# A change to a kernel

A Trainium2 kernel in raw Bass. Each change is traced through the code before it is run; then its result is given, and at the end why.

## The inputs

From the reference program:

~~~python
D_MODEL = 1024
BATCH = 1
SEQ = 512
DEPTH = 1
DEC_BATCH = 8
DEC_SEQ = 4
PAST_LEN = 2048
PAGE_SIZE = 128
HEAD_DIM = 64
H_SB = 8
H_DIL = 8
D_SB = H_SB * HEAD_DIM
D_DIL = H_DIL * HEAD_DIM
DIL_CONFIGS = ((128, 1), (512, 4), (2048, 16))
DIL_SPAN = 128
WIN_MAX = 2048
Q_BLOCK = 128
ROPE_THETA = 10000.0
SB_BIAS_INIT = -6.0
PEER_HEADS = 8
PEER_NKEYS = 128
PEER_N = PEER_NKEYS * PEER_NKEYS
PEER_DKEY = 256
PEER_TOPK = 16
PEER_TOKEN_BLOCK = 256
DN_ALPHA = (2.0 * DEPTH) ** 0.25
DN_BETA = (8.0 * DEPTH) ** -0.25
LN_EPS = 1e-5
kernel_name = 'hybrid_stickbreak_dilated_peer_step'
_drawn_inputs = setup_inputs
def setup_inputs(seed: int = 0) -> dict:
    key = jax.random.key(seed)
    ks = jax.random.split(key, 20)
    n_pages = PAST_LEN // PAGE_SIZE
    n_used = DEC_BATCH * n_pages
    n_pool = n_used + n_used // 4
    page_table = jax.random.permutation(ks[0], n_pool)[:n_used].reshape(DEC_BATCH, n_pages).astype(jnp.int32)
    n_buf = min(WIN_MAX, PAST_LEN)
    d_in = 3 * D_SB + 3 * D_DIL
    col_scale = jnp.concatenate([jnp.ones((2 * D_SB,)), jnp.full((D_SB,), DN_BETA),
                                 jnp.ones((2 * D_DIL,)), jnp.full((D_DIL,), DN_BETA)])
    w_in = jax.random.normal(ks[1], (D_MODEL, d_in), jnp.float32) * (D_MODEL ** -0.5) * col_scale[None, :]
    w_out = jax.random.normal(ks[2], (D_SB + D_DIL, D_MODEL), jnp.float32) * ((D_SB + D_DIL) ** -0.5) * DN_BETA
    return {
        'x_prompt': jax.random.normal(ks[3], (BATCH, SEQ, D_MODEL), jnp.float32),
        'x_sample': jax.random.normal(ks[4], (DEC_BATCH, DEC_SEQ, D_MODEL), jnp.float32),
        'cache_k_sb': jax.random.normal(ks[5], (n_pool, PAGE_SIZE, H_SB, HEAD_DIM), jnp.float32),
        'cache_v_sb': jax.random.normal(ks[6], (n_pool, PAGE_SIZE, H_SB, HEAD_DIM), jnp.float32) * DN_BETA,
        'page_table': page_table,
        'state_k_win': jax.random.normal(ks[7], (DEC_BATCH, n_buf, H_DIL, HEAD_DIM), jnp.float32),
        'state_v_win': jax.random.normal(ks[8], (DEC_BATCH, n_buf, H_DIL, HEAD_DIM), jnp.float32) * DN_BETA,
        'w_in': w_in,
        'w_out': w_out,
        'sb_logit_bias': SB_BIAS_INIT + 0.1 * jax.random.normal(ks[17], (H_SB,), jnp.float32),
        'ln1_g': 1.0 + 0.02 * jax.random.normal(ks[9], (D_MODEL,), jnp.float32),
        'ln1_b': 0.02 * jax.random.normal(ks[10], (D_MODEL,), jnp.float32),
        'peer_wq': jax.random.normal(ks[11], (D_MODEL, PEER_HEADS * PEER_DKEY), jnp.float32) * (D_MODEL ** -0.5),
        'peer_subkeys': jax.random.normal(ks[12], (2, PEER_NKEYS, PEER_DKEY // 2), jnp.float32) * ((PEER_DKEY // 2) ** -0.5),
        'peer_u': jax.random.normal(ks[13], (PEER_N, D_MODEL), jnp.float32) * (D_MODEL ** -0.5),
        'peer_v': jax.random.normal(ks[14], (PEER_N, D_MODEL), jnp.float32) * DN_BETA,
        'ln2_g': 1.0 + 0.02 * jax.random.normal(ks[15], (D_MODEL,), jnp.float32),
        'ln2_b': 0.02 * jax.random.normal(ks[16], (D_MODEL,), jnp.float32),
    }
def setup_inputs(seed=0):
    import zlib
    import numpy as np
    out = dict(_drawn_inputs(seed))
    spreads = {}
    factors = {'sb_logit_bias': 8.0, 'ln2_g': 2.86, 'ln2_b': 2.857}
    for name, (base, spread) in spreads.items():
        noise = np.random.default_rng([zlib.crc32(name.encode()), seed]).standard_normal(out[name].shape)
        drawn = base * np.exp(spread * noise) if base else spread * noise
        out[name] = jnp.asarray(drawn.astype(out[name].dtype))
    for name, factor in factors.items():
        out[name] = (out[name] * factor).astype(out[name].dtype)
    return out
~~~

## The kernel

This version passes the check below. Parts that the changes do not touch are left out, as marked.

~~~python
from contextlib import ExitStack
import numpy as np
import concourse.bass as bass
from concourse import mybir
F32 = mybir.dt.float32
F32R = mybir.dt.float32r
I32 = mybir.dt.int32
U32 = mybir.dt.uint32
ALU = mybir.AluOpType
ACT = mybir.ActivationFunctionType
AX_X = mybir.AxisListType.X
P = 128
# ... lines 13 to 15 left out
DB, DT = 8, 4
NS = DB * DT
# ... lines 18 to 20 left out
H, HD = 8, 64
DH = H * HD
NPAIR = H // 2
# ... lines 24 to 37 left out
SCALE = HD ** -0.5
# ... lines 39 to 41 left out
LOWEST = -3.0e38
# ... lines 43 to 45 left out
SET = 4
# ... lines 47 to 49 left out
NEAR = 4
FAR = 3
NW = NEAR + FAR
# ... lines 53 to 105 left out
class Steps:
    def __init__(self, eng, sem):
        self.eng, self.sem, self.base, self.n = eng, sem, 0, 0
    def do(self, ins):
        ins.then_inc(self.sem, 1)
        self.n += 1
    def wait(self, back=0):
        self.eng.wait_ge(self.sem, self.base + (self.n - back))
    def link(self, ins):
        self.do(ins)
        self.wait()
# ... lines 117 to 119 left out
    def leave(self, turns):
        assert self.n - self.start == self.per_turn, (self.n - self.start, self.per_turn)
        self.base, self.n = 0, self.start + turns * self.per_turn
def build(nc, x_prompt, x_sample, cache_k_sb, cache_v_sb, page_table, state_k_win, state_v_win,
# ... lines 124 to 127 left out
    with ExitStack() as ctx:
# ... lines 129 to 142 left out
        def sem(name):
            name = AGAIN.get(name, name)
            if name not in made:
                made[name] = ctx.enter_context(nc.semaphore(name))
            return made[name]
# ... lines 148 to 150 left out
        def open_era(name, cols):
            era.close()
# ... lines 153 to 164 left out
        def bank(b, n=1):
            return psum[:, b * BANK:(b + n) * BANK]
# ... lines 167 to 177 left out
        k_s = {k: take(NPAIR * NS).rearrange("p (c s) -> p c s", c=NPAIR) for k in ("sb", "dil")}
        q_wide = take(NPAIR * DB * NS).rearrange("p (c b n) -> p c b n", c=NPAIR, b=DB)
# ... lines 180 to 184 left out
        k_t = {k: take(NPAIR * N).rearrange("p (c n) -> p c n", c=NPAIR) for k in ("sb", "dil")}
# ... lines 186 to 188 left out
        def end_stage(eng):
            name = eng.engine
            stage[name] = stage.get(name, 0) + 1
            eng.drain().then_inc(over, 1)
            eng.wait_ge(over, 5 * stage[name])
# ... lines 194 to 197 left out
        def await_cleared(eng):
            eng.wait_ge(sem("cleared"), 1)
# ... lines 200 to 203 left out
        def own_steps(eng, name):
            if name not in steps:
                steps[name] = Steps(eng, sem(f"{name}_step"))
# ... lines 207 to 246 left out
        def _(pool):
            def rows_out(tile, prompt, sample, name, ready, value):
# ... lines 249 to 252 left out
                else:
                    for b in range(DB):
# ... lines 255 to 257 left out
            pages = "b t p h d -> p (b t) (h d)"
            rows_out(staged[1], k_sb_prompt.rearrange(pages), k_sb_sample.rearrange("b t h d -> (b t) (h d)"),
# ... lines 260 to 262 left out
            rows_out(v_n["sb"], v_sb_prompt.rearrange(pages), v_sb_sample.rearrange("b t h d -> (b t) (h d)"),
# ... lines 264 to 267 left out
            pool.wait_ge(sem("k_dil_out"), (1 + DB) * 16)
        @part("pe")
        def _(pe):
# ... lines 271 to 284 left out
            def turn(c, tiles):
                if c < 2:
                    pe.wait_ge(sem("proj_copied"), 10 * c + 10)
                else:
                    pe.wait_ge(sem("roped"), c - 1)
                for t in tiles:
                    v = 5 * c + t
                    if v >= 4:
                        pe.wait_ge(sem("qk_copied_dve"), v - 3)
                        if (v - 4) // 5 % 2 == 0:
                            pe.wait_ge(sem("q_copied_act"), 5 * ((v - 4) // 10) + (v - 4) % 5 + 1)
                    r = rows_of(t)
                    for pair in range(NPAIR):
                        last = pe.transpose(bank(4 + v % 4)[:, pair * P:pair * P + r],
                                            staged[c % 2][0:r, t, pair * P:(pair + 1) * P], ident[0:r, 0:r])
                    last.then_inc(sem("qk_ready"), 1)
# ... lines 301 to 320 left out
        def _(act):
            for t in range(NT):
                r = rows_of(t)
                for half in range(2):
                    u = 2 * t + half
                    act.wait_ge(sem("x_t_ready"), u + 1)
                    act.activation(x_r[:, 0, 4 * half:4 * half + 4, t * P:t * P + r],
                                   bank(u % 4).rearrange("p (k n) -> p k n", k=4)[:, :, 0:r], ACT.Copy)\
                        .then_inc(sem("x_high"), 1)
            act.wait_ge(sem("staged_cleared"), 7)
            def w_high(g):
                if g < NG_IN:
                    for e in range(2):
# ... lines 334 to 336 left out
                        act.activation(w_in_r[g % 2][:, 0, 4 * e:4 * e + 4, :], w_sb[e], ACT.Copy).then_inc(sem("w_high"), 1)
            def q_copy(c):
                kind = GROUPS[c].split("_")[1]
                for t in range(NT):
# ... lines 341 to 343 left out
                    src = bank(4 + v % 4).rearrange("p (c n) -> p c n", c=NPAIR)[0:64, :, 0:r]
                    act.activation(q_z[kind].rearrange("p (c e) n -> p c e n", e=2)[0:64, :, 0, t * P:t * P + r],
                                   src, ACT.Copy).then_inc(sem("q_copied_act"), 1)
            w_high(0)
            w_high(1)
            for c in range(len(GROUPS)):
# ... lines 350 to 355 left out
                for g in (2 * c, 2 * c + 1):
                    for t in range(NT):
                        u = NT * g + t
                        act.wait_ge(sem("proj_ready"), u + 1)
                        act.activation(proj_out(c, g % 2, t), bank(u % 4)[0:rows_of(t), 0:WC], ACT.Copy)\
# ... lines 361 to 365 left out
        def _(dve):
# ... lines 367 to 374 left out
            def qk_copy(c):
                kind = GROUPS[c].split("_")[1]
                for t in range(NT):
# ... lines 378 to 380 left out
                    src = bank(4 + v % 4).rearrange("p (c n) -> p c n", c=NPAIR)[:, :, 0:r]
# ... lines 382 to 387 left out
            def rope(c):
# ... lines 389 to 394 left out
                st.do(dve.tensor_tensor(ta, x1, cos, ALU.mult))
                st.link(dve.tensor_tensor(tb, x2, sin, ALU.mult))
                st.do(dve.tensor_tensor(rope_a, rope_a, rope_b, ALU.subtract))
                st.link(dve.tensor_tensor(x1, x1, sin, ALU.mult))
                st.link(dve.tensor_tensor(tb, x2, cos, ALU.mult))
                st.link(dve.tensor_tensor(x2, x1, tb, ALU.add))
# ... lines 401 to 429 left out
            st.link(dve.memset(q_wide, 0.0))
            dve.wait_ge(sem("sample_apart"), 4)
            for pair in range(NPAIR):
# ... lines 433 to 441 left out
        work_era.close()
# ... lines 443 to 460 left out
        def _(pool):
            pool.wait_ge(sem("v_sb_out"), 2 * 16)
            pool.wait_ge(sem("v_dil_out"), (1 + DB) * 16)
# ... lines 464 to 505 left out
        def _(act):
            st = own_steps(act, "act")
            def log_part(h):
# ... lines 509 to 512 left out
                st.link(act.activation(e, sb_z[h % 3], ACT.Abs))
                st.link(act.activation(e, e, ACT.Exp, scale=-1.0))
                act.activation(e, e, ACT.Ln, bias=1.0).then_inc(sem("sb_log"), 1)
            def out(h):
                act.wait_ge(sem("sb_out"), h + 1)
                act.activation(o_nat[:, :, h * HD:(h + 1) * HD],
                               bank(6 + h % 2)[:, 0:KB * HD].rearrange("p (t d) -> p t d", t=KB), ACT.Copy)\
                    .then_inc(sem("sb_out_copied"), 1)
            log_part(0)
            for h in range(H):
# ... lines 523 to 525 left out
                act.activation(sb_z[h % 3], sb_z[h % 3], ACT.Exp).then_inc(sem("sb_weights"), 1)
# ... lines 527 to 597 left out
        def _(act):
            def exps(h):
                act.wait_ge(sem("dl_neg"), h + 1)
                for qb in range(KB):
                    a = PT_AT[qb] * P
                    x = dl_p[h % 2][:, a:a + (qb + 1) * P]
                    act.activation(x, x, ACT.Exp, bias=dl_neg[h % 2][:, qb:qb + 1],
                                   accum_out=dl_sum[h % 2][:, qb:qb + 1]).then_inc(sem("dl_exp"), 1)
            exps(0)
            for h in range(H):
# ... lines 608 to 612 left out
                act.activation(dl_t[h % 2], bank(4, 3)[:, 0:WIDE], ACT.Copy).then_inc(sem("dl_turned"), 1)
        @part("dve")
        def _(dve):
            dve.wait_ge(sem("counts_in"), 2 * 16)
            def logits(h):
# ... lines 618 to 620 left out
                for qb in range(KB):
                    a, w = PT_AT[qb] * P, (qb + 1) * P
                    dve.tensor_tensor_reduce(out=dl_p[h % 2][:, a:a + w], in0=bank(qb)[:, 0:w], in1=counts[:, qb, 0:w],
                                             scale=SCALE, scalar=LOWEST, op0=ALU.add, op1=ALU.max,
# ... lines 625 to 627 left out
            def scale(h):
# ... lines 629 to 635 left out
            for h in range(H):
# ... lines 637 to 642 left out
                if h >= 1:
                    scale(h - 1)
            scale(H - 1)
# ... lines 646 to 658 left out
        def _(act):
            for u in range(8):
                t, half = u // 2, u % 2
                act.wait_ge(sem("o_t_ready"), u + 1)
                act.activation(o_t[:, 4 * half:4 * half + 4, t * P:(t + 1) * P],
                               bank(u % 4).rearrange("p (c n) -> p c n", c=4), ACT.Copy).then_inc(sem("o_t_copied"), 1)
        for engine in programs:
            programs[engine].append(end_stage)
# ... lines 667 to 674 stand in the diff
        take_in(work_era, "sample", ALL_COLUMNS - SAMPLE - SAMPLE_R - KD * D)
        parts_tensor = work_era.enter_context(nc.sbuf_tensor("sample_parts", [P, SAMPLE_R], F32R))
        at_r = [0]
        def take_s(cols):
# ... lines 679 to 682 left out
        ss_e = take(SW)
        ss_p, ss_c = take(SW + HT), take(SW + HT)
        ss_z = take(SW + HT)
        new_z, new_e, new_p = (take(DB * HT) for _ in range(3))
        mask_sb = take(DB * HT)
        k_turned = [take(DH).rearrange("p (c n) -> p c n", c=NPAIR) for _ in range(2)]
        pv_rows = take(DH)
        PV_N = 2 * HT + 8
        pv_cols = take(NPAIR * PV_N)
        v_parts = [take_s(2 * DH).rearrange("p (x c) -> p x c", x=2) for _ in range(V_PARTS)]
        v_new_r = take_s(2 * DH).rearrange("p (x c) -> p x c", x=2)
        vw = take(NW * DH).rearrange("p (m c) -> p m c", m=NW)
        q_b = take(NPAIR * HT).rearrange("p (c n) -> p c n", c=NPAIR)
        dw_p = take(WK + NS)
        dw_t = take((NW + 1) * HT).rearrange("p (m n) -> p m n", m=NW + 1)
        dw_rows = take(DH)
        window_sb = take(WK)
        fresh_sb = take(DB * NS)
        dw_max, dw_top, dw_sum, dw_inv = (small[0:HT, 128 + 4 * i:129 + 4 * i] for i in range(4))
        dw_max2 = small[0:HT, 129:130]
        wo_tensor = work_era.enter_context(nc.sbuf_tensor("w_out_sb", [P, KD * D], F32))
        wo_sb = wo_tensor[:, :].rearrange("p (k n) -> p k n", k=KD)
        kw = wo_tensor[:, 0:NW * DH].rearrange("p (m c) -> p m c", m=NW)
        kw_t = wo_tensor[:, NW * DH:2 * NW * DH].rearrange("p (c n) -> p c n", c=NPAIR)
        near_rows = [a.rearrange("b (m p) h d -> b p m (h d)", p=P) for a in (state_k_win, state_v_win)]
        far_rows = [a.rearrange("b (m g s) h d -> b m g s (h d)", g=32, s=16) for a in (state_k_win, state_v_win)]
        w_r = take_s(2 * (SW + HT)).rearrange("p (j x n) -> p j x n", j=PAGES + 1, x=2)
        z_pages = ss_z.rearrange("p (j n) -> p j n", j=PAGES + 1)
        cache_k = cache_k_sb.rearrange("g p h d -> g p (h d)")
        cache_v = cache_v_sb.rearrange("g p h d -> g p (h d)")
        def by_b(a):
# ... lines 714 to 731 stand in the diff
                for m in range(FAR):
                    sp.dma_start(to[:, NEAR + m, :], far_rows[x][bass.ds(b, 1), m, :, 0:DT, :]
                                 .rearrange("o g s c -> (o g) s c")).then_inc(sem(name), 16)
            def window_keys(b):
                sp.wait_ge(sem("kw_turned"), b + 1)
                window(b, 0, kw, "kw_in")
            def window_values(b):
                sp.wait_ge(sem("dw_out"), b + 1)
                window(b, 1, vw, "vw_in")
# ... lines 741 to 750 left out
            def turn(b, pages, before):
                for s in range(PAGES):
                    if s < PAGES - K_SLOTS and pages:
                        keys(b, K_SLOTS + s)
                    if s >= PAGES - K_SLOTS and pages and not (isinstance(b, int) and b == DB - 1):
                        keys(b + 1, s - (PAGES - K_SLOTS))
                    if before:
                        for j in range(V_SLOTS) if s == 0 else values_at(s + 1):
# ... lines 759 to 778 stand in the diff
            turn(DB - 1, True, True)
            turn(DB, False, True)
        @part("pe")
        def _(pe):
# ... lines 783 to 786 left out
            pe.drain().then_inc(sem("kw_turned"), 1)
            pe.drain().then_inc(sem("dw_out"), 1)
            pe.drain().then_inc(sem("dw_scores"), 1)
            out = by_b(bank(6)[0:NS, 0:DB * HT])
            for pair in range(NPAIR):
# ... lines 792 to 797 left out
            pe.matmul(bank(7)[:, 0:DB * HT], lhsT=tri, rhs=new_p, start=True, stop=True).then_inc(sem("new_sums"), 1)
            def turn_page(b, j):
                pe.wait_ge(sem(f"k_page_{j % K_SLOTS}"), 32 * b + 16 * (j // K_SLOTS) + 16)
                pe.wait_ge(sem("page_copied"), PAGES * b + j + 1)
                for pair in range(NPAIR):
# ... lines 803 to 805 left out
            def score(b, j):
                if j == 0:
                    pe.wait_ge(sem("seq_logits"), 2 * b + 1)
                pe.wait_ge(sem("page_copied"), PAGES * b + j + 3)
                for pair in range(NPAIR):
                    c = j * HT + pair * 8
                    last = pe.matmul(bank(2)[:, c:c + 8].rearrange("p (e t) -> p e t", e=2), lhsT=k_turned[j % 2][:, pair, :],
# ... lines 813 to 819 stand in the diff
            def weigh(b, j):
                if j == 0:
                    pe.wait_ge(sem("weights_low"), b + 1)
                    pe.wait_ge(sem("seq_rows"), b + 1)
# ... lines 824 to 828 left out
                for x in range(2):
                    last = pe.matmul(bank(5)[0:2 * HT, :], lhsT=w_r[:, j].rearrange("p x n -> p (x n)"), rhs=v[:, x, :],
                                     start=(j == 0 and x == 0), stop=(j == PAGES and x == 1))
                last.then_inc(sem("values_used" if j < PAGES else "seq_out"), 1)
# ... lines 833 to 838 stand in the diff
            def turn_keys(b, m):
                if m == 0:
                    pe.wait_ge(sem("kw_in"), 64 * b + 64)
                    pe.wait_ge(sem("dw_rows"), b + 1)
                else:
                    pe.wait_ge(sem(f"kw_copied_{(m - 1) % 2}"), (4 - (m - 1) % 2) * b + (m - 1) // 2 + 1)
                for pair in range(NPAIR):
                    last = pe.transpose(bank(3)[:, pair * P:(pair + 1) * P], kw[:, m, pair * P:(pair + 1) * P], ident)
                last.then_inc(sem("kw_turned" if m == NW - 1 else "kw_turn"), 1)
            def window_scores(b, ranges):
                if ranges[0][0] == 0:
                    pe.wait_ge(sem("kw_copied_0"), 4 * b + 4)
                    pe.wait_ge(sem("kw_copied_1"), 3 * b + 3)
                    pe.wait_ge(sem("q_b_ready"), b + 1)
                    pe.wait_ge(sem("dw_turned"), b + 1)
                for a, w in ranges:
                    for pair in range(NPAIR):
                        rhs = kw_t[:, pair, a:a + w] if a < WK else k_s["dil"][:, pair, :]
                        last = pe.matmul(bank(6, 2)[0:HT, a:a + w], lhsT=q_b[:, pair, :], rhs=rhs,
                                         start=(pair == 0), stop=(pair == NPAIR - 1))
                if ranges[-1][0] == WK:
                    last.then_inc(sem("dw_scores"), 1)
            def turn_weights(b):
                pe.wait_ge(sem("dw_scaled"), b + 1)
                for m in range(NW + 1):
                    w = P if m < NW else NS
                    last = pe.transpose(bank(6, 2)[0:w, m * P:(m + 1) * P], dw_p[:, m * P:m * P + w], ident)
                last.then_inc(sem("dw_turn"), 1)
            def weigh_window(b, ms):
# ... lines 868 to 870 left out
                for m in ms:
                    v = vw[:, m, :] if m < NW else v_n["dil"][:, 4, :]
                    last = pe.matmul(bank(3)[0:HT, :], lhsT=dw_t[:, m, :], rhs=v, start=(m == 0), stop=(m == NW))
                if ms[-1] == NW:
# ... lines 875 to 903 stand in the diff
                        for j in values_at(s):
                            weigh(b - 1, j)
                if before:
                    weigh(b - 1, PAGES)
                if pages:
                    score(b, PAGES - 1)
                if before:
                    turn_out(b - 1)
            over_sequences(pe, turn)
        @part("pool")
        def _(pool):
            with pool.Fori(0, DB) as b:
                pool.wait_ge(sem("dw_scores"), b + 1)
# ... lines 917 to 919 left out
        def _(act):
            st = own_steps(act, "act")
            act.drain().then_inc(sem("page_copied"), 2)
            act.activation(v_new_r[:, 0, :], v_n["sb"][:, 4, :], ACT.Copy).then_inc(sem("new_v_high"), 1)
            act.wait_ge(sem("new_logits"), 1)
            st.link(act.activation(new_e[0:NS], new_z[0:NS], ACT.Abs))
            st.link(act.activation(new_e[0:NS], new_e[0:NS], ACT.Exp, scale=-1.0))
# ... lines 927 to 932 stand in the diff
                        act.wait_ge(sem("page_scored"), PAGES * b + s + 1)
# ... lines 934 to 961 stand in the diff
                        st.do(act.activation(ss_z[:, 0:SW], ss_z[:, 0:SW], ACT.Exp))
                        act.wait_ge(sem("seq_out"), b)
                        st.wait()
                        act.activation(w_r[:, :, 0, :], z_pages, ACT.Copy)\
                            .then_inc(sem("weights_high"), 1)
                    for j in values_at(s + 1):
                        act.wait_ge(sem("values_used"), PAGES * (b - 1) + j + 1)
                        act.wait_ge(sem(f"v_page_{j % V_SLOTS}"), 16 * PAGES // V_SLOTS * (b - 1) + 16 * (j // V_SLOTS) + 16)
                        act.activation(v_parts[j % V_PARTS][:, 0], v_page[j % V_SLOTS], ACT.Copy).then_inc(sem("page_v_high"), 1)
            over_sequences(act, turn, st, 3)
        @part("dve")
        def _(dve):
            st = own_steps(dve, "dve")
            st.link(dve.tensor_copy(bias_ht, bias.rearrange("p (h o) -> p h o", o=1).to_broadcast([P, H, DT])))
            st.do(dve.memset(new_z, 0.0))
            st.do(dve.memset(new_p, 0.0))
            flat_bias = small[:, 8:40]
            st.do(dve.memset(dw_p, 0.0))
            st.do(dve.memset(dw_rows, 0.0))
            st.do(dve.memset(dw_t, 0.0))
            turned = bank(6, 2).rearrange("p (m n) -> p m n", m=NW + 1)
            dve.wait_ge(sem("masks_in"), 3 * 16)
            st.wait()
            st.link(dve.tensor_tensor(by_b(mask_sb)[0:NS], by_b(mask_sb)[0:NS],
                                      flat_bias[0:NS].rearrange("p (o n) -> p o n", o=1).to_broadcast([NS, DB, HT]), ALU.add))
            st.do(dve.memset(pv_rows, 0.0))
# ... lines 988 to 990 left out
            dve.scalar_tensor_tensor(new_z[0:NS], bank(6)[0:NS, 0:DB * HT], SCALE, mask_sb[0:NS], ALU.mult, ALU.add)\
# ... lines 992 to 996 left out
            dve.tensor_tensor(new_z[0:NS], new_z[0:NS], bank(7)[0:NS, 0:DB * HT], ALU.subtract)\
# ... lines 998 to 1002 left out
            dve.drain().then_inc(sem("seq_stored"), 1)
            dve.drain().then_inc(sem("dw_turned"), 1)
            dve.drain().then_inc(sem("dw_stored"), 1)
            dve.drain().then_inc(sem("dw_rows"), 1)
            def window_logits(b):
                dve.wait_ge(sem("dw_scores"), b + 2)
                st.do(dve.tensor_tensor(dw_p[0:HT, WK:WK + NS], bank(6, 2)[0:HT, WK:WK + NS],
                                        fresh_sb[0:HT, bass.ds(b * NS, NS)], ALU.add))
                dve.tensor_tensor_reduce(out=dw_p[0:HT, 0:WK], in0=bank(6, 2)[0:HT, 0:WK], in1=window_sb[0:HT],
                                         scale=SCALE, scalar=LOWEST, op0=ALU.add, op1=ALU.max, accum_out=dw_max)\
                    .then_inc(sem("dw_logits"), 1)
                st.wait()
                dve.tensor_scalar(dw_p[0:HT, WK:WK + NS], dw_p[0:HT, WK:WK + NS], SCALE, None, ALU.mult)\
                    .then_inc(sem("dw_logits"), 1)
                dve.wait_ge(sem("dw_logits"), 2 * b + 2)
                st.link(dve.tensor_reduce(dw_max2, dw_p[0:HT, WK:WK + NS], AX_X, ALU.max))
                st.link(dve.tensor_tensor(dw_top, dw_max, dw_max2, ALU.max))
                dve.tensor_scalar(dw_top, dw_top, -1.0, None, ALU.mult).then_inc(sem("dw_top"), 1)
            def normalise(b):
                dve.wait_ge(sem("dw_exp"), b + 1)
                dve.reciprocal(dw_inv, dw_sum).then_inc(sem("dw_inverse"), 1)
                dve.wait_ge(sem("dw_inverse"), b + 1)
                dve.tensor_scalar(dw_p[0:HT], dw_p[0:HT], dw_inv, None, ALU.mult).then_inc(sem("dw_scaled"), 1)
            def copy_turned(b):
                dve.wait_ge(sem("dw_turn"), b + 1)
                dve.tensor_copy(dw_t[:, 0:NW, :], turned[:, 0:NW, 0:HT])
                dve.tensor_copy(dw_t[0:NS, NW, :], turned[0:NS, NW, 0:HT]).then_inc(sem("dw_turned"), 1)
            def window_rows(b):
                dve.wait_ge(sem("dw_out"), b + 2)
                dve.tensor_copy(dw_rows[0:HT], bank(3)[0:HT, :]).then_inc(sem("dw_rows"), 1)
            def window_store(b):
                dve.wait_ge(sem("dw_rows_turned"), b + 1)
                out = bank(4, 2)[:, 0:NPAIR * (P + 8)].rearrange("p (c n) -> p c n", c=NPAIR)
                for e in range(2):
                    r = slice(64 * e, 64 * e + 64)
                    dve.tensor_scalar(o_t[r, 4:8, bass.ds(b * DT + SEQ, DT)], out[r, :, e * DT:(e + 1) * DT],
                                      1.0, None, ALU.mult).then_inc(sem("dw_stored"), 1)
            def logits(b):
                dve.wait_ge(sem("page_scored"), PAGES * b + PAGES + 2)
                dve.scalar_tensor_tensor(ss_z[:, 0:SW].rearrange("p (j n) -> p j n", j=PAGES),
                                         bank(2).rearrange("p (j n) -> p j n", j=PAGES), SCALE,
                                         flat_bias.rearrange("p (o n) -> p o n", o=1).to_broadcast([P, PAGES, HT]),
# ... lines 1045 to 1068 stand in the diff
                        st.link(dve.tensor_scalar(ss_p[:, SW:SW + HT], by_b(new_p)[:, bass.ds(b - 1, 1), :]
                                                  .rearrange("p o n -> p (o n)"), 1.0, None, ALU.mult))
                        st.do(dve.tensor_copy(ss_c[:, SW:SW + HT], ss_p[:, SW:SW + HT]))
                        st.link(dve.tensor_tensor(ss_c[:, 0:SW], ss_p[:, 0:SW], ss_p[:, HT:SW + HT], ALU.add))
                        for step in (2, 4, 8, 16):
                            w = SW + HT - step * HT
                            ins = dve.tensor_tensor(ss_c[:, 0:w], ss_c[:, 0:w], ss_c[:, step * HT:SW + HT], ALU.add)
                            if step < 16:
                                st.link(ins)
                            else:
                                ins.then_inc(sem("seq_suffix"), 1)
                    if s == SUMS_AT:
                        dve.wait_ge(sem("seq_sums"), b)
                        dve.tensor_tensor(ss_z[:, 0:SW], ss_z[:, 0:SW], bank(4), ALU.subtract).then_inc(sem("seq_exponents"), 1)
                    if s == EXP_AT:
                        dve.wait_ge(sem("weights_high"), b)
                        dve.tensor_tensor(w_r[:, :, 1, :], z_pages, w_r[:, :, 0, :], ALU.subtract)\
                            .then_inc(sem("weights_low"), 1)
                    for j in values_at(s + 1):
# ... lines 1088 to 1099 stand in the diff
                    st.link(dve.tensor_copy(pv_cols[:, 0:NPAIR * 2 * HT].rearrange("p (c n) -> p c n", c=NPAIR),
                                            bank(4).rearrange("p (c n) -> p c n", c=NPAIR)[:, :, 0:2 * HT]))
                    for e in range(2):
                        r = slice(64 * e, 64 * e + 64)
                        dve.tensor_tensor(o_t[r, 0:4, bass.ds((b - 1) * DT + SEQ, DT)], cols[r, :, e * DT:(e + 1) * DT],
                                          cols[r, :, HT + e * DT:HT + (e + 1) * DT], ALU.add).then_inc(sem("seq_stored"), 1)
# ... lines 1106 to 1109 left out
        work_era.close()
        era.close()
# ... lines 1112 to 1121 left out
        def layer_norm(dve, st, x, g, b, count, r=P):
            for half in range(2):
                st.do(dve.bn_stats(stats[0:r, half, :], x[:, half * 512:(half + 1) * 512]))
            st.wait()
            dve.bn_aggr(mean_var[0:r], stats[0:r]).then_inc(sem("variance"), 1)
            dve.wait_ge(sem("variance"), count)
            st.do(dve.scalar_tensor_tensor(x, x, mean_var[0:r, 0:1], g[0:r], ALU.subtract, ALU.mult))
            dve.wait_ge(sem("deviation"), count)
            st.link(dve.reciprocal(inverse[0:r], deviation[0:r]))
# ... lines 1131 to 1141 left out
            def turn(t):
                pe.wait_ge(sem("normed"), t + 1)
                for half in range(2):
                    u = 2 * t + half
                    if u >= 4:
                        pe.wait_ge(sem("h1_low"), u - 3)
                    for k in range(4):
                        last = pe.transpose(bank(4 + u % 4)[:, k * P:(k + 1) * P],
                                            x_nat[:, t, (4 * half + k) * P:(4 * half + k + 1) * P], ident)
                    last.then_inc(sem("h1_t_ready"), 1)
# ... lines 1152 to 1163 left out
        def _(act):
            act.wait_ge(sem("eps_set"), 1)
            for t in range(NT):
                act.wait_ge(sem("variance"), t + 1)
                act.activation(deviation, mean_var[:, 1:2], ACT.Sqrt, bias=eps).then_inc(sem("deviation"), 1)
                for half in range(2):
                    u = 2 * t + half
                    act.wait_ge(sem("h1_t_ready"), u + 1)
                    act.activation(h1_r[:, 0, 4 * half:4 * half + 4, t * P:(t + 1) * P],
                                   bank(4 + u % 4).rearrange("p (k n) -> p k n", k=4), ACT.Copy).then_inc(sem("h1_high"), 1)
# ... lines 1174 to 1214 left out
        def top16(dve, st, values, rest, out, index, n, chunk=None):
            for c in range(n):
                st.do(dve.max(out[:, c, 0:8], values[:, c, :]))
            for c in range(n):
                st.wait(n - 1)
                st.do(dve.max_index(index[:, c, 0:8], out[:, c, 0:8], values[:, c, :]))
            for c in range(n):
                st.wait(n - 1)
                st.do(dve.match_replace(rest[:, c, :], out[:, c, 0:8], values[:, c, :], LOWEST))
            for c in range(n):
                st.wait(n - 1)
                st.do(dve.max(out[:, c, 8:16], rest[:, c, :]))
            for c in range(n):
                st.wait(n - 1)
# ... lines 1229 to 1231 left out
                else:
                    st.do(ins)
            if chunk is not None:
                dve.wait_ge(sem("top_found"), chunk + 1)
            else:
                st.wait()
# ... lines 1238 to 1276 left out
        def _(act):
            def high(g):
# ... lines 1279 to 1281 left out
                act.activation(wq_r[g % 2][:, 0], wq_sb[g % 2], ACT.Copy).then_inc(sem("w_high"), 1)
            def scores_out(c):
# ... lines 1284 to 1286 left out
                act.activation(s_copy[c % 2], bank(4 + 2 * (c % 2), 2)[:, 0:NT * P].rearrange("p (t n) -> p t n", t=NT), ACT.Copy)\
# ... lines 1288 to 1290 left out
            for c in range(NC):
                for half in range(2):
# ... lines 1293 to 1296 left out
                    act.activation(pq[c % 2][:, half * 320:(half + 1) * 320], bank(u % 4)[:, 0:320], ACT.Copy)\
# ... lines 1298 to 1344 left out
        def times_index(eng, t, e):
            x = equal[e].rearrange("p (h k a) -> p h k a", h=PH, k=TK)
            index = top_f[:, t, :, e, :].rearrange("p h (o a) -> p h o a", o=1).to_broadcast([P, PH, TK, TK])
            return eng.tensor_tensor(x, x, index, ALU.mult)
        def top_k(dve, st, t, turn):
            grid = [PH, TK, TK]
            halves = top[:, t].rearrange("p (h e) k -> p h e k", e=2)
            st.link(dve.tensor_tensor(cand.rearrange("p h (a b) -> p h a b", a=TK),
# ... lines 1353 to 1359 left out
            st.do(dve.tensor_scalar(digit_u[0], flat_i, 4, None, ALU.logical_shift_right))
            st.link(dve.tensor_scalar(digit_u[1], flat_i, 15, None, ALU.bitwise_and))
            for e in range(2):
                st.do(dve.tensor_copy(digit_f[e], digit_u[e]))
            st.wait()
# ... lines 1365 to 1368 left out
            for e in range(2):
                ins = dve.tensor_tensor(equal[e].rearrange("p (n a) -> p n a", a=TK),
# ... lines 1371 to 1373 left out
                st.do(ins)
            for e in range(2):
                st.wait(1)
                st.do(times_index(dve, t, e))
            for e in range(2):
                st.wait(1)
                st.do(dve.tensor_reduce(ijg[:, e, :], equal[e].rearrange("p (n a) -> p n a", a=TK), AX_X, ALU.add))
            dve.wait_ge(sem("gate_exp"), turn + 1)
            st.link(dve.tensor_reduce(best_sum, gate_e.rearrange("p (h k) -> p h k", h=PH), AX_X, ALU.add))
            st.link(dve.reciprocal(best_inv, best_sum))
# ... lines 1384 to 1388 left out
        wq_era.close()
# ... lines 1390 to 1394 left out
        def over_chunks(eng, t, body):
            with eng.Fori(0, TILE_CHUNKS // 2) as i:
# ... lines 1397 to 1424 left out
        def _(pool):
            for b in range(DB):
# ... lines 1427 to 1466 left out
            def turn(t):
                pe.wait_ge(sem("ijg_ready"), t + 3)
                if t >= 2:
                    pe.wait_ge(sem("table_copied"), 4 * (TILE_CHUNKS * (t - 1) + 1))
                for x in range(3):
                    last = pe.transpose(bank(0)[:, x * P:(x + 1) * P], ijg[:, x, :], ident)
                last.then_inc(sem("ijg_turn"), 1)
# ... lines 1474 to 1490 left out
        def _(act):
# ... lines 1492 to 1494 left out
            def copy(c, s, i):
                act.wait_ge(sem(f"table_out_{s}"), 16 * i + 16)
                for q in range(4):
                    act.wait_ge(sem("table_ready"), 4 * c + q + 5)
                    act.activation(table[s][:, :, 8 * q:8 * q + 8].rearrange("p i n -> p n i"),
                                   bank(2 * q, 2).rearrange("p (n i) -> p n i", n=8), ACT.Copy).then_inc(sem("table_copied"), 1)
            for turn in range(2):
                act.wait_ge(sem("best_less"), turn + 1)
                act.activation(gate_e, gate_e, ACT.Exp).then_inc(sem("gate_exp"), 1)
            for t in range(NTD + 1):
                if t < NTD:
                    act.wait_ge(sem("best_less"), t + 3)
                    act.activation(gate_e, gate_e, ACT.Exp).then_inc(sem("gate_exp"), 1)
                    act.wait_ge(sem("ijg_turn"), t + 1)
                    act.activation(ijg_t[:, :, t * P:(t + 1) * P], bank(0)[:, 0:3 * P].rearrange("p (x n) -> p x n", x=3), ACT.Copy)\
# ... lines 1510 to 1514 left out
        wq_era.close()
        era.close()
        open_era("experts", ALL_COLUMNS - KEPT - H1_R - EXPERT_R)
        expert_r = era.enter_context(nc.sbuf_tensor("expert_parts", [P, EXPERT_R], F32R))
        ctx.callback(era.close)
# ... lines 1520 to 1533 left out
        def over_turns(eng, body):
            body(0)
            with eng.Fori(0, SETS // 2 - 2) as i:
                body(i + 1)
            body(SETS // 2 - 1)
        def is_last(turn, k):
            return isinstance(turn, int) and turn == SETS // 2 - 1 and k == 2 * SET - 1
        @part("sp")
        def _(sp):
# ... lines 1543 to 1546 left out
            def load(turn):
                for k in range(2 * SET):
                    x = 2 * SET * turn + k
                    if not (isinstance(turn, int) and turn == 0 and k < 2):
# ... lines 1551 to 1558 left out
                    if k == SET + 2 and not (isinstance(turn, int) and turn == SETS // 2 - 1):
# ... lines 1560 to 1581 left out
        def _(pe):
# ... lines 1583 to 1614 left out
            def blocks(turn):
                for k in range(2 * SET):
# ... lines 1617 to 1622 left out
                    if not (isinstance(turn, int) and turn == 0 and k == 0):
                        add_up(x - 1, 1 - s, first=isinstance(turn, int) and turn == 0 and k == 1)
# ... lines 1625 to 1627 left out
        def _(act):
            act.drain().then_inc(sem("gelu_done"), 2)
            def u_high(x, s, half):
# ... lines 1631 to 1633 left out
                act.activation(u_t[s][:, 0, 4 * half:4 * half + 4, :], bank(7).rearrange("p (k j) -> p k j", k=4), ACT.Copy)\
                    .then_inc(sem("u_high"), 1)
            def v_high(x, s, loads):
                act.wait_ge(sem("y_ready"), x + 1)
                act.wait_ge(sem(f"v_in_{s}"), 16 * loads + 16)
                act.activation(v_r[s][:, 0, :], v_sb[s], ACT.Copy).then_inc(sem("v_high"), 1)
# ... lines 1640 to 1643 left out
            def weight_high(x, s):
                act.wait_ge(sem("gated"), x + 2 * SET + 1)
                act.activation(weight[s][:, 0, :], gelu[s], ACT.Copy).then_inc(sem("weight_high"), 1)
# ... lines 1647 to 1667 left out
        def _(dve):
# ... lines 1669 to 1718 left out
            def blocks(turn):
                for k in range(2 * SET):
                    x = 2 * SET * turn + k
                    s, q, r = k % 2, 2 * turn + k // SET, k % SET
                    before = not (isinstance(turn, int) and turn == 0 and k < SET)
# ... lines 1724 to 1776 left out
        def _(sp):
            sp.wait_ge(sem("y_out"), NT * 16)
            sp.wait_ge(sem("window_moved"), 2 * DB * 16)
# ... lines 1780 to 1819 left out
~~~

## The check

Each version is built for the chip and then run in the instruction-level simulator with its race detector on. The run must end, and the outputs must be finite and agree with the reference within bounds. A version can fail by a data race, a semaphore race, a deadlock, NaN or inf, wrong values, a read of memory that it has not written, or a refusal by the build. The simulator fills memory that was never written with NaN and refuses most reads of bytes that still belong to an earlier tile.

## Change 1, to the kernel above

~~~diff
--- before.py
+++ after.py
@@ -667,8 +667,9 @@
             programs[engine].append(clear_semaphores if engine == "sp" else await_cleared)
         HT = H * DT
         SW = PAGES * HT
-        SUMS_AT, EXP_AT, PV_AT = 6, 7, 8
-        TOP_AT, EXP_W_AT, TURN_W_AT, OUT_W_AT = 9, 10, 12, 13
+        SUMS_AT, EXP_AT, PV_AT = 3, 4, 8
+        TOP_AT, EXP_W_AT, NORM_AT, TURN_W_AT, OUT_W_AT = 2, 3, 4, 5, 6
+        KEYS_AT, ROWS_AT, STORE_AT = 9, 10, 11
         WK = NW * P
         V_SLOTS, V_PARTS = 4, 4
         work_era.close()
@@ -714,18 +715,23 @@
             return a.rearrange("p (b n) -> p b n", b=DB)
         def over_sequences(eng, turn, st=None, per_turn=0):
             turn(0, True, False)
-            with eng.Fori(0, DB - 1) as i:
+            with eng.Fori(0, DB - 2) as i:
                 if st:
                     st.enter(i, per_turn)
                 turn(i + 1, True, True)
                 if st:
-                    st.leave(DB - 1)
+                    st.leave(DB - 2)
+            turn(DB - 1, True, True)
             turn(DB, False, True)
+        def more(b):
+            return not (isinstance(b, int) and b >= DB - 1)
         def values_at(step):
             return range(2 * (step - PV_AT), 2 * (step - PV_AT) + 2) if PV_AT <= step < PAGES else ()
         @part("sp")
         def _(sp):
             sp.dma_start(mask_sb[0:NS, :], mask_new).then_inc(sem("masks_in"), 16)
+            sp.dma_start(window_sb[0:HT, :], count_window).then_inc(sem("masks_in"), 16)
+            sp.dma_start(fresh_sb[0:HT, :], count_fresh).then_inc(sem("masks_in"), 16)
             def window(b, x, to, name):
                 sp.dma_start(to[:, 0:NEAR, :], near_rows[x][bass.ds(b, 1), :, WIN // P - NEAR:WIN // P, :]
                              .rearrange("o p m c -> (o p) m c")).then_inc(sem(name), 16)
@@ -759,20 +765,19 @@
                             v = j if s == 0 else j + V_SLOTS
                             if v < PAGES:
                                 values(b - 1, v)
-                    if s == 2 and pages:
-                        window_values(b)
-                    if s == NW + 1 and pages and not (isinstance(b, int) and b == DB - 1):
+                    if s == 1 and more(b):
                         window_keys(b + 1)
+                    if s == ROWS_AT and more(b):
+                        window_values(b + 1)
                     if s == TOP_AT and isinstance(b, int) and b == DB - 1:
                         sp.wait_ge(sem("dw_scores"), DB + 1)
                         for k in range(KD):
                             sp.dma_start(wo_sb[:, k, :], w_out[k * P:(k + 1) * P, :]).then_inc(sem("w_out_in"), 16)
             sp.wait_ge(sem("pages_in"), 16)
+            window_keys(0)
             for j in range(K_SLOTS):
                 keys(0, j)
-            window_keys(0)
-            sp.dma_start(window_sb[0:HT, :], count_window).then_inc(sem("masks_in"), 16)
-            sp.dma_start(fresh_sb[0:HT, :], count_fresh).then_inc(sem("masks_in"), 16)
+            window_values(0)
             turn(0, True, False)
             with sp.Fori(0, DB - 2) as i:
                 turn(i + 1, True, True)
@@ -813,7 +818,7 @@
                                      rhs=q_s["sb"][:, 2 * pair:2 * pair + 2, bass.ds(b * DT, DT)], start=True, stop=True)
                 last.then_inc(sem("page_scored"), 1)
             def sums(b):
-                pe.wait_ge(sem("dw_stored"), 2 * b + 3)
+                pe.wait_ge(sem("seq_stored"), 2 * b + 1)
                 pe.wait_ge(sem("seq_suffix"), b + 1)
                 pe.matmul(bank(4), lhsT=tri, rhs=ss_p[:, 0:SW], start=True, stop=False)
                 pe.matmul(bank(4), lhsT=ones, rhs=ss_c[:, HT:SW + HT], start=False, stop=True).then_inc(sem("seq_sums"), 1)
@@ -833,6 +838,7 @@
             def turn_out(b):
                 pe.wait_ge(sem("seq_rows"), b + 2)
                 pe.wait_ge(sem("seq_stored"), 2 * b + 1)
+                pe.wait_ge(sem("dw_stored"), 2 * min(b + 2, DB) + 1 if isinstance(b, int) else 2 * b + 5)
                 for pair in range(NPAIR):
                     last = pe.transpose(bank(4)[:, pair * P:(pair + 1) * P], pv_rows[:, pair * P:(pair + 1) * P], ident)
                 last.then_inc(sem("seq_turned"), 1)
@@ -875,29 +881,31 @@
                     last.then_inc(sem("dw_out"), 1)
             def turn_rows(b):
                 pe.wait_ge(sem("dw_rows"), b + 2)
-                pe.wait_ge(sem("seq_stored"), 2 * b + 1)
+                if not (isinstance(b, int) and b == 0):
+                    pe.wait_ge(sem("seq_exponents"), b)
                 for pair in range(NPAIR):
                     last = pe.transpose(bank(4)[:, pair * P:(pair + 1) * P], dw_rows[:, pair * P:(pair + 1) * P], ident)
                 last.then_inc(sem("dw_rows_turned"), 1)
+            for m in range(NW):
+                turn_keys(0, m)
             def turn(b, pages, before):
                 for s in range(PAGES):
                     if pages:
                         turn_page(b, s)
                         if s >= 1:
                             score(b, s - 1)
-                    if before and s == 0:
-                        turn_rows(b - 1)
-                    if pages:
-                        if s < NW:
-                            turn_keys(b, s)
-                        if s == NW:
+                        if s == 0:
                             window_scores(b, ((0, BANK),))
-                        if s == NW + 1:
+                        if s == 1:
                             window_scores(b, ((BANK, WK - BANK), (WK, NS)))
                         if s == TURN_W_AT:
                             turn_weights(b)
-                        if s >= OUT_W_AT:
+                        if OUT_W_AT <= s < OUT_W_AT + 3:
                             weigh_window(b, ((0, 1, 2), (3, 4, 5), (6, 7))[s - OUT_W_AT])
+                        if s == ROWS_AT:
+                            turn_rows(b)
+                        if s >= KEYS_AT and more(b):
+                            turn_keys(b + 1, s - KEYS_AT)
                     if before:
                         if s == SUMS_AT:
                             sums(b - 1)
@@ -927,6 +935,17 @@
             act.activation(new_e[0:NS], new_e[0:NS], ACT.Ln, bias=1.0).then_inc(sem("new_log"), 1)
             act.wait_ge(sem("new_exponents"), 1)
             act.activation(new_z[0:NS], new_z[0:NS], ACT.Exp).then_inc(sem("new_weights"), 1)
+            def key_copy(b, m):
+                if m == 0:
+                    act.wait_ge(sem("dw_scores"), b + 1)
+                if m < NW - 1:
+                    act.wait_ge(sem("kw_turn"), (NW - 1) * b + m + 1)
+                else:
+                    act.wait_ge(sem("kw_turned"), b + 2)
+                act.activation(kw_t[:, :, m * P:(m + 1) * P], bank(3).rearrange("p (c n) -> p c n", c=NPAIR), ACT.Copy)\
+                    .then_inc(sem("kw_copied_0"), 1)
+            for m in range(0, NW, 2):
+                key_copy(0, m)
             def turn(b, pages, before):
                 for s in range(PAGES):
                     if pages:
@@ -934,28 +953,17 @@
                         act.wait_ge(sem("page_turned"), PAGES * b + s + 1 + K_SLOTS)
                         act.activation(k_turned[s % 2], bank(s % 2).rearrange("p (c n) -> p c n", c=NPAIR), ACT.Copy)\
                             .then_inc(sem("page_copied"), 1)
-                        if s < NW and s % 2 == 0:
-                            if s == 0:
-                                act.wait_ge(sem("dw_scores"), b + 1)
-                            if s < NW - 1:
-                                act.wait_ge(sem("kw_turn"), (NW - 1) * b + s + 1)
-                            else:
-                                act.wait_ge(sem("kw_turned"), b + 2)
-                            act.activation(kw_t[:, :, s * P:(s + 1) * P], bank(3).rearrange("p (c n) -> p c n", c=NPAIR), ACT.Copy)\
-                                .then_inc(sem("kw_copied_0"), 1)
                         if s == EXP_W_AT:
                             act.wait_ge(sem("dw_top"), b + 1)
                             act.activation(dw_p[0:HT], dw_p[0:HT], ACT.Exp, bias=dw_top, accum_out=dw_sum).then_inc(sem("dw_exp"), 1)
+                        if s >= KEYS_AT and (s - KEYS_AT) % 2 == 0 and more(b):
+                            key_copy(b + 1, s - KEYS_AT)
                     if not before:
                         continue
                     if s == 0:
                         act.wait_ge(sem("seq_logits"), 2 * b + 1)
-                        st.do(act.activation(ss_e, ss_z[:, 0:SW], ACT.Abs))
-                    if s == 1:
-                        st.wait()
-                        st.do(act.activation(ss_e, ss_e, ACT.Exp, scale=-1.0))
-                    if s == 2:
-                        st.wait()
+                        st.link(act.activation(ss_e, ss_z[:, 0:SW], ACT.Abs))
+                        st.link(act.activation(ss_e, ss_e, ACT.Exp, scale=-1.0))
                         act.activation(ss_e, ss_e, ACT.Ln, bias=1.0).then_inc(sem("seq_log"), 1)
                     if s == EXP_AT:
                         act.wait_ge(sem("seq_exponents"), b)
@@ -1045,24 +1053,37 @@
                                          ALU.mult, ALU.add).then_inc(sem("seq_logits"), 1)
                 dve.tensor_scalar(ss_z[:, SW:SW + HT], by_b(new_z)[:, bass.ds(b, 1), :].rearrange("p o n -> p (o n)"),
                                   1.0, None, ALU.mult).then_inc(sem("seq_logits"), 1)
+            def key_copy(b, m):
+                dve.wait_ge(sem("kw_turn"), (NW - 1) * b + m + 1)
+                dve.tensor_copy(kw_t[:, :, m * P:(m + 1) * P], bank(3).rearrange("p (c n) -> p c n", c=NPAIR))\
+                    .then_inc(sem("kw_copied_1"), 1)
+            for m in range(1, NW, 2):
+                key_copy(0, m)
+            def window_step(b, s):
+                if s == TOP_AT:
+                    window_logits(b)
+                if s == NORM_AT:
+                    normalise(b)
+                if s == TURN_W_AT:
+                    copy_turned(b)
+                if s == KEYS_AT:
+                    window_rows(b)
+                if s == STORE_AT:
+                    window_store(b)
+                if s > KEYS_AT and (s - KEYS_AT) % 2 == 1 and more(b):
+                    key_copy(b + 1, s - KEYS_AT)
             def turn(b, pages, before):
                 for s in range(PAGES):
-                    if before and s == 1:
-                        window_store(b - 1)
-                    if pages:
-                        if s < NW and s % 2 == 1:
-                            dve.wait_ge(sem("kw_turn"), (NW - 1) * b + s + 1)
-                            dve.tensor_copy(kw_t[:, :, s * P:(s + 1) * P], bank(3).rearrange("p (c n) -> p c n", c=NPAIR))\
-                                .then_inc(sem("kw_copied_1"), 1)
-                        if s == TOP_AT:
-                            window_logits(b)
-                        if s == TURN_W_AT - 1:
-                            normalise(b)
-                        if s == TURN_W_AT:
-                            copy_turned(b)
-                    if not before:
-                        continue
-                    if s == 3:
+                    if pages and s in (TOP_AT, NORM_AT, KEYS_AT):
+                        window_step(b, s)
+                    if before:
+                        page_step(b, s)
+                    if pages and s not in (TOP_AT, NORM_AT, KEYS_AT):
+                        window_step(b, s)
+                close(b, pages, before)
+            def page_step(b, s):
+                if True:
+                    if s == 0:
                         dve.wait_ge(sem("seq_log"), b)
                         dve.wait_ge(sem("seq_logits"), 2 * b + 1)
                         st.do(dve.scalar_tensor_tensor(ss_p[:, 0:SW], ss_z[:, 0:SW], 0.0, ss_e, ALU.max, ALU.add))
@@ -1088,12 +1109,12 @@
                         dve.wait_ge(sem("page_v_high"), PAGES * (b - 1) + j + 1)
                         dve.tensor_tensor(v_parts[j % V_PARTS][:, 1], v_page[j % V_SLOTS], v_parts[j % V_PARTS][:, 0], ALU.subtract)\
                             .then_inc(sem("page_v_low"), 1)
+            def close(b, pages, before):
                 if before:
                     dve.wait_ge(sem("seq_out"), b + 1)
                     dve.tensor_copy(pv_rows[0:2 * HT], bank(5)[0:2 * HT, :]).then_inc(sem("seq_rows"), 1)
                 if pages:
                     logits(b)
-                    window_rows(b)
                 if before:
                     dve.wait_ge(sem("seq_turned"), b)
                     cols = pv_cols.rearrange("p (c n) -> p c n", c=NPAIR)
~~~

### Trace

1. Hunks in order.
 - Constants: SUMS_AT 3, EXP_AT 4, PV_AT 8; TOP_AT 2, EXP_W_AT 3, NORM_AT 4, TURN_W_AT 5, OUT_W_AT 6, KEYS_AT 9, ROWS_AT 10, STORE_AT 11.
 - `over_sequences`: loop of DB-2 trips, turn 7 peeled; `more(b)` added.
 - sp: mask loads first, keys and values of the window prefetched one sequence ahead (`kw`, `vw`).
 - pe: `sums` waits on seq_stored; `turn_out` waits on dw_stored; `turn_rows` waits on seq_exponents; bank 3 turns move to steps 9 to 15; scores move to steps 0 and 1.
 - act: `key_copy`; three softplus steps run at s=0.
 - dve: `key_copy`, `window_step`, `page_step`, `close`; `window_rows` moves to step 9, `window_store` to step 11.

2. Step coverage. KEYS_AT=9 with PAGES=16 gives m = 0..6, which is NW=7. act copies at s=9,11,13,15 (m=0,2,4,6) and dve at s=10,12,14 (m=1,3,5). `s > KEYS_AT and (s - KEYS_AT) % 2 == 1` gives 10, 12, 14. All seven are copied.

3. Bank 3 counts. `turn_keys(b,0)` waits kw_in 64b+64 and dw_rows b+1. dw_rows has 1 from the drain. For turn_keys(0,0), 1 is met. For turn_keys(b+1,0) at s=9 of turn b, dw_rows ≥ b+2 needs window_rows(b), which dve issues at s=9 after dw_out ≥ b+2. PE's dw_out(b) comes at s=8 (m=7 in the third group), drain plus b+1 gives b+2. This closes: bank 3 is read before it is rewritten.
 The next turn of keys waits on kw_copied of m-1. kw_copied_0 per sequence is 4, kw_copied_1 is 3; m=1: kw_copied_0 ≥ 4b+1, m=2: kw_copied_1 ≥ 3b+1. These agree.

4. Does weigh_window(b) in bank 3 at s=6 start after the last key copy of sequence b? window_scores(b) at s=0 waits kw_copied_0 ≥ 4b+4 and kw_copied_1 ≥ 3b+3, earlier on PE. That orders it.

5. kw_t overwrite. `key_copy(b+1,0)` on act waits dw_scores ≥ b+2: drain 1 plus scores b gives b+2. Scores(b) have read kw_t. dve's key_copy(b+1,1) waits kw_turn ≥ 6(b+1)+2; turn_keys(b+1,1) on PE comes after scores(b) on the same engine, and matmuls complete in program order. kw_turn per sequence is 6 and kw_turned is the seventh with 1 from the drain: key_copy(b,6) waits b+2, which is right.

6. kw DMA. `window_keys(b)` waits kw_turned ≥ b+1. window_keys(0): 1 by the drain. window_keys(b+1) at s=1 of turn b: ≥ b+2, after turn_keys(b,6), issued in the previous turn or prologue. `kw` aliases `wo_tensor`, and w_out loads at TOP_AT=2 in turn 7 after dw_scores ≥ 9, so scores(7) are complete, which read kw_t. kw was read earlier by PE transposes. This closes.

7. vw DMA. window_values(b+1) at s=10 waits dw_out ≥ b+2, after weigh_window(b). window_values(0) in the prologue: dw_out ≥ 1, drain. Left-out lines of weigh_window wait on vw_in. The count depends on b only, one load of four DMAs per b; unchanged. sp in turn b at s=10: earlier K and V waits must not need what PE does later. PE reaches dw_out(b) at s=8 with page-turn needs up to 8, whose keys sp issued earlier. At sp step s=10 it has already issued keys(b,13) or so, depending on K_SLOTS; the order is no worse for PE's step 8.
 Does a keys wait at sp step s block on PE? keys(b, K_SLOTS+s) needs page s turned; nothing there needs later sp issues.

8. Masks. Previously mask loads of window and fresh were issued after `pages_in`; dve waits masks_in 3*16. Three loads, total 48, met. Ordering is now earlier, harmless. Does any other engine's wait on masks_in at 16 exist? None is printed.

9. PE prologue: `for m in range(NW): turn_keys(0, m)` sits after the new_sums code. It needs act `key_copy(0,m)` after `new_weights`, and dve key_copy(0,m) after its prologue. act key_copy(0,0) waits dw_scores ≥ 1: drain. dve waits in its prologue for new_log and new_weights from act and PE's new_sums, issued before. PE turn_keys(0,0) waits dw_rows ≥ 1, dve's drain after its prologue: the dve key copies are defined after that. No cycle.

10. Banks 6 and 7. The prologue uses bank 6 and 7 for new logits and sums; window_scores(0) waits dw_turned ≥ 1, a dve drain after reading both. window_scores(b) waits dw_turned ≥ b+1, copy_turned(b-1). turn_weights(b) writes bank 6,7 after dw_scaled(b), which follows window_logits reads. Bank 6/7 is otherwise untouched.
 Does the pool Fori use dw_scores ≥ b+1 for q_b? Lines 917 to 919 write q_b, presumably for q_b_ready; q_b of b after scores b-1. In the prologue q_b(0) waits dw_scores ≥ 1. Fine.

11. window_logits(b) at dve s=2 overwrites dw_p. It needs turn_weights(b-1) done reading: dw_scores ≥ b+2 means scores(b) on PE, after turn_weights(b-1). dw_exp: act at s=3 waits dw_top ≥ b+1; normalise at s=4 waits dw_exp; PE turn_weights at 5 waits dw_scaled; copy_turned at 5 waits dw_turn. dw_t overwrite: weigh_window(b-1) precedes on PE. Closed. dw_max writes: the `dw_logits` wait remains inside, `2b+2`.

12. Bank 4 users: sums(b-1) at s=3, subtraction by dve at s=3, turn_rows(b) at s=10 into bank 4, window_store at s=11, turn_out(b-1) at the end, cols copied by dve in close.
 - sums(b-1) waits seq_stored ≥ 2(b-1)+1: drain 1 plus 2 per close. In turn b, sums(x=b-1) requires stores for x-1 = b-2, numbered 0..b-2, i.e. 2(b-1) plus 1. Right. Must also follow window_store(b-1) of turn b-1: dw_stored is no longer waited here. turn_out(b-2) in turn b-1 waited dw_stored. For b=1: sums(0) in turn 1, turn 0 had before=False, so no turn_out. seq_stored ≥ 1 is met by the drain. Can window_store(0), reading bank 4/5 at dve s=11 of turn 0, be unordered with sums(0)? sums(0) also waits seq_suffix ≥ 1, incremented by dve in turn 1 at s=0, after window_store(0) on dve. Is VectorE completion in order?

13. dve's queue is strict FIFO, yet two Vector instructions can overlap without a wait. Between window_store(0) and the seq_suffix increment stand several `st.link` waits; window_store increments dw_stored, not st. Semaphore increments fire at completion, in FIFO order, so the suffix completion implies the earlier completion on one FIFO engine. Before the change the wait on dw_stored stood explicitly. Does the race detector accept FIFO completion? Old code offers a comparison: PE's kw_turned relies on in-order completion; on dve `copy_turned` increments only with its second copy, and `window_store` releases. In copy_turned the first tensor_copy has no increment, so the detector must count a compute instruction's increment as covering its engine's earlier compute instructions. The same holds for `logits` waits.

14. Bank 5: `out = bank(4, 2)[:, 0:NPAIR*(P+8)]` gives 4×136=544 columns, rearranged with n=136; chunk c starts at 136c. turn_rows writes at `pair * P` = 128c, in bank 4 only. Reading `out[r, :, e*DT:...]` at column 136c + 4e: pair c head 2c+e rows at (2c+e)*4 = 8c+4e, so 128c+8c+4e = 136c+4e. Maximum 412, inside bank 4. However the view crosses into bank 5 only beyond 512; elements touched reach 3·136+8=416. The detector should use elements.
 Bank 5 is in use by weigh(b-1) at steps from 8 to the end: PE writes it while dve window_store at s=11 reads bank 4. Formerly the store was at s=1, when bank 5 was idle. Does the access pattern touch bank 5? The slice has [136,4],[1,4]; no element there reaches 512. No collision by elements.
 The left-out lines of `weigh` do not alter this.

15. turn_rows(b) at s=10 waits dw_rows ≥ b+2 and, unless b=0 as int, seq_exponents ≥ b. sums(b-1) read by the dve subtraction in turn b is increment number b. Right. It must also follow the close of turn b-1 reading bank 4: seq_exponents of turn b is after that on dve. For b=0 nothing earlier used bank 4 apart from earlier stages; stage end is a barrier.

16. turn_out(b-1) at the end of turn b waits dw_stored. In turn b (x=b-1), formula register: 2x+5 = 2b+3: drain 1 plus 2 per store for 0..b gives 1+2(b+1)=2b+3. Right. Turn 7: x=6 int: 2·min(8,8)+1 = 17, equal to 2·7+3. Turn 8: x=7: min(9,8)=8, 17. Right. Turn 1..6 use loop values; total DB stores.

17. dw_rows overwrite: window_rows(b) at s=9 on dve, PE read in turn_rows(b-1) at its s=10 of turn b-1. dve waits dw_out ≥ b+2, PE order covers it.

18. Steps bookkeeping: act per_turn 3: two links plus `st.do(... Exp)` at EXP_AT = 3. Fine. In leave, base=0 and n = start+turns·per_turn with DB-2=6, then turn 7 (before) does 3, turn 8 does 3, Python-tracked. For dve, the per_turn constant at 1106 onward is left out; the added or removed st instructions in a turn: window_store none, key copies none, so per_turn is equal. pe and pool use no st or are unaffected. The pool Fori still runs DB times.
 Mixed order: `st.wait()` inside window_logits then page steps; full linking keeps counts monotone.

19. dve order at s=2..4. act at s=0 waits seq_logits and gives seq_log; dve s=0 waits seq_log. act s=0 first waits page_turned ≥ 16b+s+1+K_SLOTS; PE turn_page(b,0) before window_scores(b) at s=0, fine. PE score(b,0) at s=1 waits page_copied ≥ 16b+3, act's copy of page 0 gives 2+16b+1. Also seq_logits ≥ 2b+1. PE score at s=1 fine.
 PE s=3: page work, sums(b-1) waits seq_suffix, dve s=0. dve s=2 window_logits waits scores(b), PE s=1. dve s=3 page_step waits seq_sums from PE s=3: after turn_page(3), score(2), which need act's s=2,3 copies. act s=3 copies first, then waits dw_top (dve s=2). act s=4 waits seq_exponents (dve s=3), then seq_out ≥ b. PE turn_page 4 needs page_copied 16b+5 = act copy s=2. No cycle.
 dve s=4: normalise waits dw_exp; page_step waits weights_high. PE s=5 turn_weights, dve s=5 copy_turned waits dw_turn: PE turn_page(5), score(4) need act copies 4; act s=5 free. Fine.

20. act s=9: copy of page 9, then key_copy(b+1,0) waits kw_turn from PE s=9, after turn_page(9), score(8) (act copy 8). PE s=9 turn_keys waits dw_rows from dve s=9, first in dve's step. dve s=8 must finish page_step: values_at(9) gives j=2,3, waits page_v_high from act s=8. act s=8 needs values_used ≥ 16(b-1)+j+1 with +drain offset left out, for j=2,3; unchanged offsets. dve s=9 window_rows precedes page_v waits. PE turn_keys(b+1,1) at s=10 waits act's copy at s=9; act issues it before its values. PE s=9 weigh(j=2,3) needs dve lows of s=8. Then s=10: turn_rows waits dw_rows, fine; dve s=10: page_step (j=6,7... needs act s=10 highs), then key_copy m=1. act s=10 highs j=4+2=6,7 wait values_used for j-4=2,3, PE s=9: before. PE s=11 turn_keys m=2 waits dve s=10 copy, before weigh at s=11. dve s=10's page_step needs only act s=10, which needs PE s=9. No cycle.
 act s=11: key copy waits PE turn_keys at s=11, needing dve s=10. dve s=11: page_step waits act s=11 highs, needing PE values_used of s=10: fine; then window_store. PE s=15: turn_keys m=6 kw_turned; act s=15 fine. The kw_in wait for b+1 was issued by sp at s=1.

21. sp versus values: sp s=10 waits dw_out(b), PE s=8, which needs values j=0,1 on page_v parts loaded at sp s=0 (slots 4) and later at s=8. PE step 8 precedes sp 10. sp s=1 waits kw_turned(b) prior. Fine. keys(b+1,…) waits unaffected.

22. Shared Fori symbolics: `more(b)` with b an expression in the loop is true; b+1 ≤ 7 there (b up to 6). Turn 7 int gives False; turn 0 int True. turn 8: pages False; PE turn_keys guarded inside `if pages`; act the same; dve window_step guarded. `min(b+2, DB)` guarded by isinstance. `ss_z` reads: logits(b) at close of turn b overwrites ss_z after w_r low read in dve; unchanged. ss_e written at s=0: dve's read in the previous turn at s=0 precedes seq_logits. SUMS/EXP earlier: w_r high write waits seq_out ≥ b, closed.
 PE weigh waits weights_low, seq_rows. score(b,j) writes bank 2 after logits(b-1): seq_logits. Fine.

23. Weighing. The riskiest new access is bank 4 rewritten by sums(b-1) with no dw_stored wait; `seq_suffix`, incremented by dve after `window_store`, closes it, helped by `turn_out`'s dw_stored wait. Second is the bank 4,2 view beside bank 5, closed by the element extent 416. The forecast is a pass, with residual doubt in left-out lines and the detector's treatment of these orders.

Verdict before the run: it passes the check (chance of passing: 77 in 100).

### Result

The version passed the check.

## Why change 1 passed

A near version deadlocked:

~~~text
DeadlockException: Deadlock detected!
simulate(): machine quiescent with 15 timeline(s) still parked — deadlock:
  Core 0: PE waits for DVE, DVE waits for ACT, ACT waits for PE.
  The program has branches, so an instruction said to be still to come may never run.
  Core 0: PE is stuck at I-5005 (Matmult, kernel.py:852): dl_neg (Sem111) is 2 and must be >= 3. DVE I-10761 (TensorCopy, kernel.py:1040) would add 1, but comes 3 instructions after I-10755, where DVE is stuck; 1 more instruction would add to it.
[cut]
~~~

From that version to this one:

~~~diff
--- before.py
+++ after.py
@@ -1075,9 +1075,9 @@
             def turn(b, pages, before):
                 for s in range(PAGES):
-                    if pages and s in (TOP_AT, NORM_AT):
+                    if pages and s in (TOP_AT, NORM_AT, KEYS_AT):
                         window_step(b, s)
                     if before:
                         page_step(b, s)
-                    if pages and s not in (TOP_AT, NORM_AT):
+                    if pages and s not in (TOP_AT, NORM_AT, KEYS_AT):
                         window_step(b, s)
                 close(b, pages, before)
~~~

The easiest place to break is dve at step 9. There `turn_keys(b + 1, 0)` on PE waits `dw_rows` ≥ b+2, because bank 3 still holds the window output that `window_rows(b)` copies out. In the same step act runs `key_copy(b + 1, 0)`, which waits for that turn, before it makes the high parts of values 4 and 5. dve's `page_step` waits for those parts through `page_v_high`. `KEYS_AT` in the first tuple of dve's `turn` puts `window_rows(b)` ahead of `page_step`, so the ring stays open.

The near version lacked `KEYS_AT` there and ran `page_step` first. Its message gives exactly that ring: "PE waits for DVE, DVE waits for ACT, ACT waits for PE". PE needs 3 and finds 2. That fits turn 1, where the wait is b+2 = 3, with one count from the drain and one from turn 0. Turn 0 has no `page_step`, so it passed. The message calls the semaphore `dl_neg`; it is likely `dw_rows` under a reused name, since `sem` maps names through `AGAIN`. The TensorCopy still to come is likely the one in `window_rows`.

The deciding rule comes from the code's waits and each engine's program order, and the message confirms it.

On a chip. No chip run of this version is shown, and a pass in the simulator leaves that open.

The trace in hindsight. The forecast was right. Step 20 decided it: "dve s=9 window_rows precedes page_v waits" is the order the near version lacked. Step 19 is false in "which need act's s=2,3 copies": `score(b, 2)` waits 16b+5, and with the drain's 2 that is the copy of s=2; `turn_page(b, 3)` waits 16b+4, the copy of s=1. Nothing rests on it. Step 21 is false in "and later at s=8": values 0 and 1 are loaded at s=0 alone, and sp's later value loads follow `values_at(s + 1)`, so they begin at s=7. Nothing rests on that either. Step 10's q_b writer, step 18's dve count per turn, step 20's values_used offset and step 7's "keys(b,13) or so" rested on left-out lines or a guess. The pass settles, for the checker only, the doubts in steps 13 and 14 about dve completion order and the view reaching toward bank 5.

To carry over. When work is moved between steps of a pipeline over several engines, check within each step which handoff an engine issues before its own blocking wait, and follow the ring in the first turn where both halves of the body run.
